# A change to a kernel

A Trainium2 kernel in raw Bass. Each change is traced through the code before it is run; then its result is given, and at the end why.

## The inputs

From the reference program:

~~~python
D_MODEL = 1024
BATCH = 1
SEQ = 1024
DEPTH = 1
N_MIXERS = 3
NORM_EPS = 1e-6
POOL_WINDOWS = (2, 4, 8, 16)
POOL_GROUPS = len(POOL_WINDOWS)
POOL_CH = D_MODEL // POOL_GROUPS
SCONV_WIDTH = 3
SSM_EXPAND = 2
SSM_D_INNER = SSM_EXPAND * D_MODEL
SSM_HEAD_DIM = 64
SSM_HEADS = SSM_D_INNER // SSM_HEAD_DIM
SSM_GROUPS = 4
SSM_STATE = 128
SSM_CONV_WIDTH = 4
SSM_CHUNK = 128
SSM_CONV_DIM = SSM_D_INNER + 2 * SSM_GROUPS * SSM_STATE
SSM_IN_DIM = SSM_D_INNER + SSM_CONV_DIM + SSM_HEADS
MOE_GROUPS = 4
MOE_EXPERTS_PER_GROUP = 8
MOE_EXPERTS = MOE_GROUPS * MOE_EXPERTS_PER_GROUP
MOE_TOP_K = 2
MOE_D_FF = 512
MOE_BLOCK = 128
N_POOL_LAYERS = len(range(0, DEPTH, N_MIXERS))
N_SCONV_LAYERS = len(range(1, DEPTH, N_MIXERS))
N_SSM_LAYERS = len(range(2, DEPTH, N_MIXERS))
kernel_name = "hybrid_pool_conv_ssd_hmoe"
_drawn_inputs = setup_inputs
def setup_inputs(seed: int = 0) -> dict:
    key = jax.random.key(seed)
    ks = jax.random.split(key, 24)
    f32 = jnp.float32
    d = D_MODEL
    def nrm(k, shape, fan_in):
        return jax.random.normal(k, shape, f32) * (fan_in ** -0.5)
    def gain(k, shape):
        return 1.0 + 0.05 * jax.random.normal(k, shape, f32)
    dt0 = jnp.exp(jax.random.uniform(ks[13], (N_SSM_LAYERS, SSM_HEADS), f32)
                  * (np.log(0.1) - np.log(0.001)) + np.log(0.001))
    dt_bias = dt0 + jnp.log(-jnp.expm1(-dt0))
    a_log = jnp.log(jax.random.uniform(ks[14], (N_SSM_LAYERS, SSM_HEADS), f32, 1.0, 16.0))
    return {
        "x": jax.random.normal(ks[0], (BATCH, SEQ, d), f32),
        "norm_mix": gain(ks[1], (DEPTH, d)),
        "norm_ffn": gain(ks[2], (DEPTH, d)),
        "norm_final": gain(ks[3], (d,)),
        "pool_w": nrm(ks[4], (N_POOL_LAYERS, POOL_GROUPS, POOL_CH, POOL_CH), POOL_CH),
        "pool_scale": gain(ks[5], (N_POOL_LAYERS, d)),
        "sconv_in_w": nrm(ks[6], (N_SCONV_LAYERS, d, 3 * d), d),
        "sconv_taps": nrm(ks[7], (N_SCONV_LAYERS, SCONV_WIDTH, d), SCONV_WIDTH),
        "sconv_out_w": nrm(ks[8], (N_SCONV_LAYERS, d, d), d),
        "ssm_in_w": nrm(ks[9], (N_SSM_LAYERS, d, SSM_IN_DIM), d),
        "ssm_conv_w": nrm(ks[10], (N_SSM_LAYERS, SSM_CONV_WIDTH, SSM_CONV_DIM), SSM_CONV_WIDTH),
        "ssm_conv_b": 0.01 * jax.random.normal(ks[11], (N_SSM_LAYERS, SSM_CONV_DIM), f32),
        "ssm_dt_bias": dt_bias,
        "ssm_a_log": a_log,
        "ssm_d": gain(ks[12], (N_SSM_LAYERS, SSM_HEADS)),
        "ssm_norm_w": gain(ks[15], (N_SSM_LAYERS, SSM_D_INNER)),
        "ssm_out_w": nrm(ks[16], (N_SSM_LAYERS, SSM_D_INNER, d), SSM_D_INNER),
        "router_group_w": nrm(ks[17], (DEPTH, d, MOE_GROUPS), d),
        "router_group_b": 0.01 * jax.random.normal(ks[18], (DEPTH, MOE_GROUPS), f32),
        "router_expert_w": nrm(ks[19], (DEPTH, d, MOE_EXPERTS), d),
        "router_expert_b": 0.01 * jax.random.normal(ks[20], (DEPTH, MOE_EXPERTS), f32),
        "expert_w_gu": nrm(ks[21], (DEPTH, MOE_EXPERTS, d, 2 * MOE_D_FF), d),
        "expert_w_down": nrm(ks[22], (DEPTH, MOE_EXPERTS, MOE_D_FF, d), MOE_D_FF),
    }
def setup_inputs(seed=0):
    import zlib
    import numpy as np
    out = dict(_drawn_inputs(seed))
    spreads = {}
    factors = {'router_group_b': 3.305, 'router_expert_b': 4.576}
    for name, (base, spread) in spreads.items():
        noise = np.random.default_rng([zlib.crc32(name.encode()), seed]).standard_normal(out[name].shape)
        drawn = base * np.exp(spread * noise) if base else spread * noise
        out[name] = __import__('jax').numpy.asarray(drawn.astype(out[name].dtype))
    for name, factor in factors.items():
        out[name] = (out[name] * factor).astype(out[name].dtype)
    return out
~~~

## The kernel

This version passes the check below. Parts that the changes do not touch are left out, as marked.

~~~python
from contextlib import ExitStack
import numpy as np
import concourse.bass as bass
from concourse import mybir
def hybrid_pool_moe(nc, x, norm_mix, norm_ffn, norm_final, pool_w, pool_scale,
                    w_rg, b_rg, w_re, b_re, w_gu, w_down, out):
    f32, f32r, bf16, f16 = mybir.dt.float32, mybir.dt.float32r, mybir.dt.bfloat16, mybir.dt.float16
    i32, u32 = mybir.dt.int32, mybir.dt.uint32
    ALU, ACT, AX = mybir.AluOpType, mybir.ActivationFunctionType, mybir.AxisListType.X
    P = 128
    TOKENS, D = x.shape[1], x.shape[2]
    TILES = TOKENS // P
# ... lines 13 to 16 left out
    E = w_re.shape[2]
    NJ = E // NG
    NL = NG + E
    K = 2
    F = w_down.shape[2]
    KD, KF = D // P, F // P
    N = 512
    OVERFLOW, MORE = K * TOKENS // P + 2, TOKENS // P - 1
    BLOCKS = E + OVERFLOW + 1
# ... lines 26 to 32 stand in the diff
    SMALLS = (LAST_SMALL - FIRST_SMALL) // EVERY + 1
    HEAD = 4
# ... lines 35 to 41 stand in the diff
    x_rows = x[0]
    out_rows = out[0]
    normed = nc.dram_tensor("normed", [TOKENS, D], f32).ap()
    total = nc.dram_tensor("total", [TOKENS, D], f32).ap()
    ctx = ExitStack()
    with ctx:
        def sem(name):
            return ctx.enter_context(nc.semaphore(name))
        KB = 1024
        ARENA = 204 * KB
        base = (nc.sbuf_base + 31) // 32 * 32
        ctx.enter_context(nc.sbuf_tensor("arena", [P, ARENA // 4], f32))
        def at(name, shape, dt, offset):
            return nc.alloc_sbuf_tensor_at(name, shape, dt, offset=base + offset)
        def small(name, shape, dt):
            return ctx.enter_context(nc.sbuf_tensor(name, shape, dt))
        SLOT = 4 * PAIR
        raw = [at(f"raw{q}", [P, PAIR], f32, q * SLOT) for q in range(RAW)]
        w_lo = [at(f"w_lo{q}", [P, PAIR], f32r, q * SLOT) for q in range(RAW)]
        HI = RAW * SLOT
# ... lines 62 to 69 stand in the diff
        MIX, RES, RW = MIX_SLOT * SLOT, RES_SLOT * SLOT, RW_SLOT * SLOT
        res = at("res", [P, TILES, D], f32, RES)
# ... lines 72 to 82 stand in the diff
        raw_of, hi_of, raw_free, hi_free, raw_loads = [], [], [], [], []
        in_raw, in_hi, loads = [-1] * RAW, [-1] * SPLIT, [0] * RAW
# ... lines 85 to 90 stand in the diff
            raw_free.append(in_raw[r] + 1)
            hi_free.append(in_hi[h] + 1)
# ... lines 93 to 101 stand in the diff
        XS = 3
        xs = [at(f"xs{n}", [P, XS, D], bf16, HI + n * XS * 2 * KB) for n in range(3)]
        x_rest = at("x_rest", [P, D], f32, HI + 3 * XS * 2 * KB)
        pw_hi = at("pw_hi", [P, KD, 2 * P], f32r, MIX)
        pw_lo = at("pw_lo", [P, KD, 2 * P], f32r, MIX + 8 * KB)
        pt_hi = [at(f"pt_hi{n}", [P, KD, P], f32r, where) for n, where in enumerate((MIX + 16 * KB, WORK + 28 * KB))]
        pt_lo = [at(f"pt_lo{n}", [P, KD, P], f32r, where) for n, where in enumerate((MIX + 20 * KB, NFIN))]
        nx = at("nx", [P, 2, D], f32, WORK)
        band0 = at("band0", [P, NG, P], bf16, WORK)
        nxT = at("nxT", [P, 2, KD, P], f32, WORK + 8 * KB)
        band = at("band", [P, NG, P], bf16, WORK + 16 * KB)
        halo = at("halo", [P, NG, HALO], bf16, WORK + 18 * KB)
        wr = at("wr", [P, KD, NL], f32, WORK + 18 * KB + 256)
        tri = at("tri", [P, P], bf16, WORK + 19 * KB + 512)
        ones = at("ones", [P, P], bf16, WORK + 19 * KB + 768)
        iota_p = at("iota_p", [P, P], bf16, WORK + 20 * KB)
        iota_b = at("iota_b", [P, NJ], f32, WORK + 20 * KB + 256)
        nf_cols = at("nf_cols", [P, KD], f32, WORK + 19 * KB + 384)
        token_of = at("token_of", [P, K * TILES], f32, WORK + 20 * KB + 448)
        junk = at("junk", [P, D], bf16, WORK + 22 * KB)
        nf_all = at("nf_all", [P, D], f32, WORK + 24 * KB)
        pw_in = at("pw_in", [P, KD, 2 * P], f32, RW)
        pw = at("pw", [P, KD, 2 * P], f32, RW + 8 * KB)
        sc_row = at("sc_row", [1, D], f32, RW + 16 * KB)
        ones_row = at("ones_row", [1, P], f32, RW + 20 * KB)
        nm_rows = at("nm_rows", [KD, P], f32, RW + 22 * KB + 768)
        wr_g = at("wr_g", [P, KD * NG], f32, WORK + 4 * KB)
        wr_e = at("wr_e", [P, KD * E], f32, WORK + 4 * KB + 128)
# ... lines 130 to 148 left out
        room(WORK + 28 * KB, WORK + 32 * KB)
        is_row = tmp("is_row", [KT, P], bf16)
        room(WORK + 20 * KB + 576, WORK + 22 * KB)
# ... lines 152 to 164 left out
        room(NFIN, NFIN + 4 * KB)
# ... lines 166 to 169 left out
        room(WORK + 12 * KB, WORK + 16 * KB)
        key = tmp("key", [E])
# ... lines 172 to 177 left out
        room(WORK + 28 * KB, WORK + 32 * KB)
        both = tmp("both", [2 * E])
        both_turned = tmp("both_turned", [P])
        x0_hi = at("x0_hi", [P, KD, P], f32r, WORK + 24 * KB)
        x0_lo = at("x0_lo", [P, KD, P], f32r, WORK + 20 * KB)
        BINS = OVERFLOW + 1
        PAD = E // 2
        room(6 * SLOT, 12 * SLOT)
# ... lines 186 to 220 left out
        src_now = small("src_now", [P, XG], i32)
# ... lines 222 to 228 left out
        PT, PY, NXT, LG, MISC, SLOTS = bank(0, 2), bank(2, 2), bank(4, 2), bank(6), bank(7), bank(0)
        GU, Y, XT, HT = bank(0, 2), bank(2, 2), bank(4, 2), bank(6)
# ... lines 231 to 234 left out
        BOTH_SMALL = MISC[0:H, 8 * E:8 * E + 2 * SMALLS].rearrange("p (n c) -> p n c", n=2)
# ... lines 236 to 294 left out
        summed = sem("summed")
# ... lines 296 to 304 left out
        raw_in = [sem(f"raw_in{i}") for i in range(RAW)]
        hi_done = sem("hi_done")
        lo_done = sem("lo_done")
        pair_used = sem("pair_used")
        idx_now = sem("idx_now")
        gathered = [sem(f"gathered{i}") for i in range(XG)]
        gate_put = sem("gate_put")
        x_turned = sem("x_turned")
        x_hi_done = sem("x_hi_done")
        x_split = sem("x_split")
        silu_done = sem("silu_done")
        hid_made = sem("hid_made")
        hid_turned = sem("hid_turned")
# ... lines 318 to 324 left out
        late_in = [sem(f"late_in{k}") for k in range(LATE)]
# ... lines 326 to 333 left out
        def expert(s):
            swapped = {0: E - 1, E - 1: 0, 3 * NJ - 1: E - LATE, E - LATE: 3 * NJ - 1}
            return swapped.get(s, s) if isinstance(s, int) else s
        def is_small(s0):
            return FIRST_SMALL <= s0 <= LAST_SMALL and (s0 - FIRST_SMALL) % EVERY == 0
        def small_turn(q0, turn):
            return turn + (q0 - FIRST_SMALL) // EVERY
        def pair(s, j):
            if isinstance(s, int) and s == 0:
                return j
            if isinstance(s, int) and s == E:
                return PER_STEP * E - (PER_STEP - GU_PAIRS) + (j - GU_PAIRS)
            return s * PER_STEP + (j - (PER_STEP - GU_PAIRS))
        def raw_at(s0, j):
# ... lines 348 to 354 stand in the diff
            return min(4, 2 + max(0, s - (E - LATE - 1)))
        def pw_low(eng, h):
            half = slice(h * KD // 2, (h + 1) * KD // 2)
            eng.tensor_tensor(pw_lo[:, half, :], pw[:, half, :], pw_hi[:, half, :].bitcast(f32),
                              ALU.subtract).then_inc(pw_split, 1)
        def bc(ap, axis, shape):
            return ap.unsqueeze(axis).to_broadcast(shape)
        def by_k(ap):
            return ap.rearrange("p (k i) -> p k i", k=K)
        def landed(q, turn):
            return raw_loads[q]
        def parts(s0):
            return [j for j in range(PER_STEP) if (j < GU_PAIRS or s0 > 0) and (j >= GU_PAIRS or s0 < E)]
        def main_steps(step):
            for s in range(E + 1):
                step(s, s, 0)
        def h_split_at(s0):
            return GU_PAIRS if s0 == 1 else 2
        def place(m):
            s, j = next((s, j) for s in range(FREE_STEP, E + 1) for j in parts(s) if pair(s, j) == m)
            return s, s, j
        def up_to(following, one, s, n):
            while following[0] < min(start(s) + n, MAIN):
# ... lines 378 to 384 stand in the diff
        def _(sp):
            def load_x(i):
                sp.dma_start(res[:, i, :], x_rows[i * P:(i + 1) * P, :]).then_inc(x_in[i], 16)
            load_x(0)
            sp.dma_start(nm_rows[:], norm_mix.rearrange("a (j p) -> (a j) p", p=P)).then_inc(nm_in, 16)
            sp.dma_start(sc_row[:], pool_scale).then_inc(scale_in, 16)
            sp.dma_start(pw_in[:], pool_w[0].rearrange("g (j p) d -> p (g j) d", p=P)).then_inc(mix_w_in, 16)
            load_x(1)
            load_x(2)
            sp.dma_start(nf_all[:], norm_ffn.to_broadcast([P, D])).then_inc(nf_in, 16)
# ... lines 395 to 401 left out
            def load(s, s0, j, e):
# ... lines 403 to 405 left out
                sp.dma_start(raw[q][:], src[bass.ds(e, 1), :, c * PAIR:(c + 1) * PAIR]
                             .rearrange("a p n -> (a p) n")).then_inc(raw_in[q], 16)
            def expert_of(s):
                if isinstance(s, int) and not HEAD <= s < HEAD + RANKED:
# ... lines 410 to 412 left out
            def step(s, s0, turn):
                if s0 == HEAD:
# ... lines 415 to 417 left out
                for j in parts(s0):
                    if isinstance(s, int) and pair(s, j) == RW_SLOT:
                        sp.wait_ge(pw_split, 2)
                    if isinstance(s, int) and RES_SLOT <= pair(s, j) < MIX_SLOT:
                        for i in (2 * (pair(s, j) - RES_SLOT), 2 * (pair(s, j) - RES_SLOT) + 1):
                            sp.wait_ge(res_made, i + 1)
                            sp.dma_start(total[i * P:(i + 1) * P, :], res[:, i, :])\
                                .then_inc(res_stored, 16)
                        sp.wait_ge(nx_made, i + 1)
                        sp.wait_ge(nx_turned, i + 1)
# ... lines 428 to 434 stand in the diff
                    elif not (isinstance(s, int) and pair(s, j) < RAW):
                        sp.wait_ge(pair_used, pair(s, j) - RAW + 1)
                    before = pair(s0, j) - FLIGHT
                    if before >= 0:
# ... lines 439 to 445 stand in the diff
            n = sp.value_load(n_over[0:1, 0:1], min_val=0, max_val=OVERFLOW)
            def finish(turn):
                for i in range(TILES):
                    sp.wait_ge(pair_used, end_free[i // 2])
                    sp.dma_start(end_tile(i), total[i * P:(i + 1) * P, :]).then_inc(y_in[i], 16)
                for i in range(TILES):
                    sp.wait_ge(out_made, turn * TILES + i + 1)
                    sp.dma_start(out_rows[i * P:(i + 1) * P, :], end_tile(i)).then_inc(out_stored, 16)
            sp.wait_ge(y_stored, 16 * (E - LATE))
            finish(0)
            with sp.If(n):
                sp.wait_ge(out_stored, 16 * TILES)
                sp.wait_ge(late_stored, 16 * LATE)
                sp.wait_ge(over_listed, 1)
                sp.wait_ge(pair_used, MAIN)
                with sp.Fori(0, n) as v:
                    e = sp.value_load(over_e[0:1, bass.ds(v, 1)], min_val=0, max_val=E - 1)
                    for j in range(PER_STEP):
                        sp.wait_ge(pair_used, v * PER_STEP + (MAIN - PER_STEP + j + 1))
                        src = gu_rows if j < GU_PAIRS else dn_rows
                        c = j if j < GU_PAIRS else j - GU_PAIRS
                        sp.dma_start(raw[j][:], src[bass.ds(e, 1), :, c * PAIR:(c + 1) * PAIR]
                                     .rearrange("a p n -> (a p) n")).then_inc(raw_in[j], 16)
                sp.wait_ge(y_stored, n * 16 + 16 * E)
                sp.wait_ge(pair_used, n * PER_STEP + MAIN)
# ... lines 471 to 473 left out
            sp.wait_ge(late_stored, 16 * LATE)
        @block.gpsimd
        def _(pool):
# ... lines 477 to 509 left out
            def slot_ranks(where):
                nc.gpsimd.iota(where, [[1, 4], [4, 8], [32, 2], [H, 2]], base=0, channel_multiplier=0,
# ... lines 512 to 527 left out
            fixed = [expert(p) for p in range(HEAD)] + [expert(p) for p in range(E - LATE, E)]
            for n, e in enumerate(fixed):
                nc.gpsimd.memset(key_base[:, e:e + 1], float(STATIC * (n + 1)))
            runs = want[:, HEAD:HEAD + EVERY * SMALLS].rearrange("p (i u) -> p i u", u=EVERY)
            nc.gpsimd.iota(want[:, 0:HEAD], [[1, HEAD]], base=RANKED, channel_multiplier=0,
# ... lines 533 to 537 left out
            nc.gpsimd.memset(want[:, E - LATE - 1:E - LATE], float(RANKED - 1))
            nc.gpsimd.iota(want[:, E - LATE:E], [[1, LATE]], base=RANKED + HEAD, channel_multiplier=0,
                           allow_small_or_imprecise_dtypes=True)
            nc.gpsimd.tensor_scalar(apart[:, 0:1], e_col[:], float(E), float(STATIC), ALU.is_ge, ALU.mult)
            nc.gpsimd.tensor_scalar(apart[:, 1:2], e_col[:], float(E), float(STATIC), ALU.is_lt, ALU.mult)
            nc.gpsimd.tensor_tensor(eye2[:], ident[:, 0:E], ident[:, E:2 * E], ALU.add).then_inc(sort_consts, 1)
# ... lines 544 to 555 left out
            def gather_rows(g, rows, most, slots=P):
                pool.indirect_dma_start(
                    out=xg[0:slots, g, :], out_offset=None, in_=normed[:, :],
# ... lines 559 to 564 left out
            def scatter_rows(rows, most, slots=P):
                pool.indirect_dma_start(
                    out=total[:, :], out_offset=bass.IndirectOffsetOnAxis(ap=rows[0:slots].bitcast(u32), axis=0),
                    in_=ysb[0:slots, :], in_offset=None, bounds_check=most, oob_is_err=False,
                    compute_op=ALU.add).then_inc(y_stored, 16)
# ... lines 570 to 579 left out
            def scatter(s):
                pool.wait_ge(y_stored, s * 16)
                pool.wait_ge(y_copied, s + 1)
                scatter_rows(src_all[:, column(s)], TOKENS - 1, H if is_small(s) else P)
# ... lines 584 to 589 left out
            for s in range(XG):
                gather_rows(s, src_all[:, column(expert(s))], TOKENS - 1)
            def step(s, s0, turn):
# ... lines 593 to 595 left out
                if s < E - XG:
                    pool.wait_ge(x_turned, s + 1)
                    if s == 0:
                        gather(XG, 0, 1, src_all[:, column(expert(XG))])
                    else:
                        gather_rows(s % XG, src_all[:, column(s + XG)], TOKENS - 1, H if is_small(s + XG) else P)
                if 1 < s <= E - LATE:
                    scatter(s - 1)
            main_steps(step)
            pool.wait_ge(over_made, 1)
            n = pool.value_load(n_over[0:1, 0:1], min_val=0, max_val=OVERFLOW)
# ... lines 607 to 612 stand in the diff
                                        bounds_check=TOKENS - 1, oob_is_err=False).then_inc(late_in[k], 16)
            pool.wait_ge(out_stored, 16 * TILES)
            for k in range(LATE):
                pool.wait_ge(late_made, k + 1)
                pool.indirect_dma_start(out=out_rows[:, :], out_offset=late_rows(k), in_=late_tile(k),
                                        in_offset=None, bounds_check=TOKENS - 1, oob_is_err=False)\
                    .then_inc(late_stored, 16)
            with pool.If(n):
                pool.wait_ge(late_stored, 16 * LATE)
                pool.wait_ge(pair_used, MAIN)
                pool.wait_ge(y_copied, E - IN_BANKS)
                for k, kept in enumerate((ysb[:], kept_y[0][:], kept_y[1][:])):
                    if k > 0:
                        pool.wait_ge(late_kept, k)
                    pool.indirect_dma_start(out=total[:, :], out_offset=late_rows(k), in_=kept, in_offset=None,
                                            bounds_check=TOKENS - 1, oob_is_err=False,
                                            compute_op=ALU.add).then_inc(y_stored, 16)
                    pool.wait_ge(y_stored, 16 * (E - LATE + k + 1))
# ... lines 631 to 644 left out
        def _(act):
            chain = [0]
            def sum_squares(where, rows, i, sums):
                chain[0] += 1
                nc.scalar.activation(where, rows, ACT.Square, accum_out=sums[:, i:i + 1])\
                    .then_inc(act_step, 1)
            def root(i, sums, roots):
                act.wait_ge(act_step, chain[0])
                return nc.scalar.activation(roots[:, i:i + 1], sums[:, i:i + 1], ACT.Sqrt,
                                            scale=1.0 / D, bias=eps[:])
            def root_mean_square(where, rows, i, sums, roots):
                sum_squares(where, rows, i, sums)
                return root(i, sums, roots)
# ... lines 658 to 684 left out
            def router_exps():
# ... lines 686 to 689 left out
                nc.scalar.activation(warm[:, 1:2], eps[:], ACT.Silu)
            def split_pair(s, s0, j, turn=0):
                q = raw_at(s0, j)
                act.wait_ge(raw_in[q], landed(pair(s0, j), turn))
                if isinstance(s, int) and s >= FREE_STEP:
                    act.wait_ge(pair_used, hi_free[pair(s, j)])
                elif not (isinstance(s, int) and pair(s, j) < SPLIT):
                    act.wait_ge(pair_used, pair(s, j) - SPLIT + 1)
# ... lines 698 to 735 left out
            def split_x_block(s, few=False):
                act.wait_ge(x_turned, s + 1)
                if few:
                    nc.scalar.activation(x_hi[:, :, 0:H], XT.rearrange("p (k t) -> p k t", k=KD)[:, :, 0:H],
# ... lines 740 to 743 left out
            def copy_lower(s, gu_end):
                act.wait_ge(pair_used, gu_end)
                act.wait_ge(hid_made, s)
                nc.scalar.activation(lower[0:H, :], GU[H:P, :], ACT.Copy).then_inc(lower_copied, 1)
# ... lines 748 to 750 left out
                    act.wait_ge(turned, 1)
                    nc.scalar.activation(x0_hi[:, half, :].rearrange("p k t -> p (k t)"),
                                         XT[:, h * N:(h + 1) * N], ACT.Copy).then_inc(split, 1)
            def silu_block(s, gu_end, gu=GU):
                act.wait_ge(pair_used, gu_end)
                if not (isinstance(s, int) and s == 0):
                    act.wait_ge(hid_made, s)
                nc.scalar.activation(silu[:], gu[:, 0:F], ACT.Silu).then_inc(silu_done, 1)
# ... lines 759 to 765 stand in the diff
                    act.wait_ge(pair_used, dn_end)
                nc.scalar.activation(hi[:].rearrange("p k t -> p (k t)"), turned, ACT.Copy)\
                    .then_inc(h_hi_done, 1)
            def copy_y(gates, dn_end, stored, y=Y):
                act.wait_ge(pair_used, dn_end)
                if stored is not None:
                    act.wait_ge(y_stored, stored * 16)
                nc.scalar.activation(ysb[:], y, ACT.Identity, scale=gates).then_inc(y_copied, 1)
# ... lines 774 to 778 left out
            def early_step(s):
                for j in parts(s):
# ... lines 781 to 790 left out
                    if s >= 1 and j == h_split_at(s):
                        split_h_block(s - 1, None if s == 1 else pair(s - 1, PER_STEP - 1) + 1)
# ... lines 793 to 803 left out
            def step(s, s0, turn):
# ... lines 805 to 809 left out
                if s == E:
                    act.wait_ge(pair_used, end_free[TILES // 2])
                    for i in range(3):
                        final_square(i, 0)
                    nc.scalar.activation(warm[:, 1:2], eps[:], ACT.Silu)
                if is_small(s - 1):
# ... lines 816 to 818 left out
                    silu_of_sums(s - 1, small_turn(s - 1, 0))
                else:
                    silu_block(s - 1, start(s - 1) + GU_PAIRS)
                    if s < E:
                        split_x_block(s, is_small(s))
                up_to(split_next, split_pair, s, n + 2)
                if s == E:
                    final_square(3, 0)
                    split_h_block(s - 1, end_free[TILES // 2], hi=h2_hi)
# ... lines 828 to 831 left out
                if s == E - 1:
                    up_to(split_next, split_pair, s, 2 * PER_STEP)
                    act.wait_ge(pair_used, start(s))
                    act.wait_ge(y_stored, 16 * (E - LATE))
                    col = E - LATE
                    nc.scalar.activation(ysb[:], Y, ACT.Identity, scale=gate_all[:, col:col + 1])\
                        .then_inc(y_copied, 1)
            def final_square(i, turn):
                act.wait_ge(y_in[i], 16 * (turn + 1))
                root_mean_square(end_junk[:], end_tile(i), i, ss, rs).then_inc(squares3, 1)
            split_next = [FIRST]
# ... lines 843 to 850 left out
            for k in range(LATE):
                late_squares(k)
            with act.If(n):
                act.wait_ge(pair_used, MAIN)
                for k, y in enumerate((Y, GU)):
# ... lines 856 to 858 left out
                with act.Fori(0, n) as v:
                    first = v * PER_STEP + MAIN
                    def over_pair(j):
                        act.wait_ge(raw_in[j], v * 16 + 16 * (loads[j] + 1))
                        act.wait_ge(pair_used, first + (j - SPLIT + 1))
                        nc.scalar.activation(w_hi[:, j % SPLIT, :], raw[j][:], ACT.Copy)\
# ... lines 865 to 870 left out
                    for j in range(GU_PAIRS, PER_STEP):
                        over_pair(j)
                    act.wait_ge(gate_put, v + 2)
                    copy_y(gate_now[:], first + PER_STEP, v + E, y=OVER_Y)
# ... lines 875 to 877 left out
        def _(dve):
# ... lines 879 to 887 left out
            def make_rest(i):
# ... lines 889 to 891 left out
                V.scalar_tensor_tensor(x_rest[:], res[:, i, :], rs[:, i:i + 1], xs[0][:, i % XS, :],
                                       ALU.mult, ALU.subtract).then_inc(rest_made, 1)
# ... lines 894 to 906 left out
            for g, w in enumerate(WINDOWS):
                last = V.tensor_scalar(short0[:, g:g + 1], count0[:, g:g + 1], -1.0, float(w), ALU.mult, ALU.add)
            link(last)
            scale_x(0)
            for g, w in enumerate(WINDOWS):
                V.scalar_tensor_tensor(band0[:, g, :], ident[:], short0[:, g:g + 1], band[:, g, :],
                                       ALU.mult, ALU.add)
            make_rest(0)
            dve.wait_ge(nm_turned, 1)
            for g, w in enumerate(WINDOWS):
                last = V.tensor_scalar(nm[:, 2 * g:2 * g + 2], MISC[:, 2 * g:2 * g + 2], 1.0 / w, None,
                                       ALU.mult)
            link(last)
            def make_pool_w(h):
                for c in range(h * KD // 2, (h + 1) * KD // 2):
                    g = c // 2
                    last = V.scalar_tensor_tensor(pw[:, c, :], pw_in[:, c, :], nm[:, c:c + 1],
                                                  PY[:, g * 2 * P:(g + 1) * 2 * P], ALU.mult, ALU.mult)
# ... lines 925 to 938 left out
            for g, w in enumerate(WINDOWS):
                last = V.tensor_scalar(fix0[:, g:g + 1], fix0[:, g:g + 1], float(w), None, ALU.mult)
            link(last)
            split_rest(1)
            def add_mixed(i):
                dve.wait_ge(mixed, i + 1)
                if i == 0:
                    for g in range(NG):
                        c = slice(g * 2 * P, (g + 1) * 2 * P)
                        last = V.scalar_tensor_tensor(res[:, i, c], PY[:, c], fix0[:, g:g + 1],
                                                      res[:, i, c], ALU.mult, ALU.add)
                else:
                    last = V.tensor_tensor(res[:, i, :], PY, res[:, i, :], ALU.add)
                last.then_inc(res_made, 1)
            def norm_2(m):
# ... lines 954 to 957 left out
                V.scalar_tensor_tensor(nx[:, m % 2, :], res[:, m, :], rs2[:, m:m + 1], nf_all[:],
                                       ALU.mult, ALU.mult).then_inc(nx_made, 1)
            def low_pair(s, s0, j):
                q = raw_at(s0, j)
                dve.wait_ge(hi_done, pair(s, j) + 1)
                V.tensor_tensor(w_lo[q][:], raw[q][:], hi_at(s0, j).bitcast(f32), ALU.subtract)\
                    .then_inc(lo_done, 1)
            def take_logits(i0, i1, last_bank):
                n = i1 - i0
                i = slice(i0, i1)
                sums = last_bank[:, 0:n * NL].rearrange("p (i e) -> p i e", e=NL)
                dve.wait_ge(logits_done, i1)
                link(V.tensor_tensor(logit[:, i, :], sums, bc(rs2[:, i], 2, [P, n, NL]), ALU.mult))
                link(V.tensor_tensor(logit[:, i, :], logit[:, i, :], bc(bias[:], 1, [P, n, NL]), ALU.add))
            def choose(i0, i1):
# ... lines 973 to 979 left out
                def first_max(onehot, src, top, scratch, count, shape):
                    link(V.tensor_reduce(top, src, AX, ALU.max))
                    link(V.tensor_tensor(scratch, src, bc(top, 2, shape), ALU.is_lt))
                    link(V.scalar_tensor_tensor(scratch, scratch, float(count), bc(iota_b[:, 0:count], 1, shape),
                                                ALU.mult, ALU.add))
# ... lines 985 to 987 left out
                link(V.tensor_tensor(el, el, bc(first_g[:, i, :], 3, S48), ALU.mult))
                link(V.tensor_reduce(of_group, el.rearrange("p i g j -> p i j g"), AX, ALU.add))
                link(first_max(first_e[0][:, i, :], of_group, t8[1][:, i], scratch, NJ, S8))
                V.tensor_tensor(of_k[0], bc(first_g[:, i, :], 3, S48), bc(first_e[0][:, i, :], 2, S48), ALU.mult)
                link(V.scalar_tensor_tensor(second, first_e[0][:, i, :], -3.0e38, of_group, ALU.mult, ALU.add))
                link(first_max(first_e[1][:, i, :], second, t8[4][:, i], scratch, NJ, S8))
                link(V.tensor_tensor(of_k[1], bc(first_g[:, i, :], 3, S48), bc(first_e[1][:, i, :], 2, S48), ALU.mult))
                return V.tensor_tensor(chosen[:, i, :], pick[:, 0, i, :], pick[:, 1, i, :], ALU.add)
            for i in range(TILES + 1):
# ... lines 997 to 1006 left out
                if i == 1:
                    dve.wait_ge(router_w_in, 48)
                    V.tensor_tensor(wr[:, :, 0:NG], wr_g[:].rearrange("p (k e) -> p k e", k=KD),
                                    bc(nf_cols[:], 2, [P, KD, NG]), ALU.mult)
                    V.tensor_tensor(wr[:, :, NG:NL], wr_e[:].rearrange("p (k e) -> p k e", k=KD),
                                    bc(nf_cols[:], 2, [P, KD, E]), ALU.mult).then_inc(wr_made, 1)
# ... lines 1013 to 1031 left out
            V.tensor_tensor(token_at[:], pick16, bc(token_of[:], 2, hot), ALU.mult)
            dve.wait_ge(ranked, 1)
            link(V.tensor_tensor(prod[:], pick[:],
                                 MISC[:, 0:TILES * E].rearrange("p (i e) -> p i e", e=E).unsqueeze(1)
                                 .to_broadcast([P, K, TILES, E]), ALU.mult))
            link(V.tensor_reduce(by_k(rank16[:]), prod[:], AX, ALU.add))
# ... lines 1038 to 1042 left out
            V.tensor_scalar(src_all[:, 0:E], SLOTS[:, 0:E], float(TOKENS), None, ALU.add)\
# ... lines 1044 to 1047 left out
            def sort_experts():
                rows = slice(0, 2 * E)
                dve.wait_ge(sort_consts, 1)
                link(V.scalar_tensor_tensor(key[:], counts[:], float(E), key_base[:], ALU.mult, ALU.add))
                link(V.tensor_tensor(own[rows, :], key[rows, :], eye2[rows, :], ALU.mult))
                link(V.tensor_reduce(key_col[rows, :], own[rows, :], AX, ALU.add))
                V.tensor_scalar(over_them[0:E, :], key[0:E, :], key_col[0:E, :], None, ALU.is_gt)
                link(V.tensor_scalar(under[rows, :], key[rows, :], key_col[rows, :], None, ALU.is_lt))
                link(V.tensor_reduce(place_col[rows, :], under[rows, :], AX, ALU.add))
                link(V.tensor_tensor(place_two[rows, :], apart[rows, :],
                                     place_col[rows, :].to_broadcast([2 * E, 2]), ALU.add))
# ... lines 1059 to 1061 left out
            def take_order():
                dve.wait_ge(ordered, 1)
                V.tensor_copy(order[0:1, :], ORDER[0:1, :]).then_inc(order_made, 1)
                V.tensor_scalar(extra[:], PLACES, float(SMALLS), float(H), ALU.is_lt, ALU.mult)
# ... lines 1066 to 1073 left out
            def tables_by_step():
# ... lines 1075 to 1077 left out
                small_cols = slice(FIRST_SMALL, LAST_SMALL + 1, EVERY)
                V.tensor_copy(src_all[:, 0:E], BOTH_POS[:, 0:E])
                link(V.tensor_copy(gate_all[:, 0:E], BOTH_POS[:, E:2 * E]))
                V.tensor_copy(src_all[0:H, small_cols], BOTH_SMALL[:, 0, :])
                V.tensor_copy(gate_all[0:H, small_cols], BOTH_SMALL[:, 1, :]).then_inc(pos_made, 1)
            def overflow_count():
                link(V.tensor_tensor(counts[:], counts[:], extra[:], ALU.add))
                link(V.tensor_tensor(over[:], bc(counts[:], 2, [P, E, MORE]),
                                     bc(steps7[:], 1, [P, E, MORE]), ALU.is_gt))
                link(V.tensor_reduce(n_over_f[:], over[:].rearrange("p e n -> p (e n)"), AX, ALU.add))
                V.tensor_copy(n_over[:], n_over_f[:]).then_inc(over_made, 1)
            def gates():
                dve.wait_ge(g_exp, 1)
                link(V.tensor_reduce(t8[5][:], gexp[:], AX, ALU.add))
                dve.wait_ge(e_exp, 1)
                link(V.scalar_tensor_tensor(t8[6][:], t8[3][:], 1.0, t8[5][:], ALU.add, ALU.mult))
                link(V.reciprocal(gate[:, 0:TILES], t8[6][:]))
                link(V.tensor_tensor(gate[:, TILES:KT], gate[:, 0:TILES], t8[3][:], ALU.mult))
# ... lines 1096 to 1101 left out
                for n in range(3):
                    last = V.tensor_tensor(gate_of[n][:], pick16, bc(gate_part[:, n, :], 2, hot), ALU.mult)
                last.then_inc(gate_of_made, 1)
            def overflow_tables():
# ... lines 1106 to 1114 left out
                over_link(V.tensor_reduce(run[0][:, PAD:], over_hot[:], AX, ALU.add))
                over_link(V.tensor_copy(e32[0][:], run[0][:, PAD:]))
                a, b, shift = run[0], run[1], 1
                while shift < E:
                    over_link(V.tensor_tensor(b[:, PAD:], a[:, PAD:], a[:, PAD - shift:PAD + E - shift], ALU.add))
# ... lines 1120 to 1123 left out
                over_link(V.tensor_reduce(late_n[:], late[:], AX, ALU.add))
                V.tensor_scalar(over_e[:], late_n[:], float(E - 1), None, ALU.min).then_inc(over_listed, 1)
                over_link(V.tensor_tensor(e32[1][:], ends, e32[0][:], ALU.subtract))
                over_link(V.tensor_tensor(over_prod[:], pick[:], e32[1][:].unsqueeze(1).unsqueeze(1).to_broadcast([P, K, TILES, E]),
                                     ALU.mult))
                over_link(V.tensor_reduce(by_k(k16[0][:]), over_prod[:], AX, ALU.add))
                over_link(V.tensor_tensor(over_prod[:], pick[:], extra[:].unsqueeze(1).unsqueeze(1)
                                          .to_broadcast([P, K, TILES, E]), ALU.mult))
                over_link(V.tensor_reduce(by_k(k16[3][:]), over_prod[:], AX, ALU.add))
                over_link(V.tensor_tensor(k16[3][:], k16[3][:], rank16[:], ALU.add))
# ... lines 1134 to 1138 left out
                over_link(V.tensor_tensor(k16[0][:], k16[0][:], k16[2][:], ALU.add))
                over_link(V.scalar_tensor_tensor(k16[3][:], k16[2][:], 0.0, k16[0][:], ALU.is_gt, ALU.mult))
                over_link(V.tensor_tensor(over_bin[:], bc(over_iota[:, 0:BINS], 1, bins), bc(k16[3][:], 2, bins),
                                     ALU.is_equal))
                V.tensor_tensor(over_at[:], over_bin[:], bc(over_token[:], 2, bins), ALU.mult)
                for n in range(3):
                    V.tensor_tensor(over_gate[n][:], over_bin[:], bc(gate_part[:, n, :], 2, bins), ALU.mult)
# ... lines 1146 to 1149 left out
                V.tensor_scalar(src_all[:, E:E + OVERFLOW], OVER_SLOTS[:, 1:BINS], float(TOKENS), None, ALU.add)
                V.tensor_copy(gate_all[:, E:E + OVERFLOW], OVER_GATES[:, 1:BINS]).then_inc(over_tables, 1)
            def low_x(s, few=False):
                dve.wait_ge(x_hi_done, s + 1)
                if few:
                    V.tensor_tensor(x_hi[:, :, H:P], XT.rearrange("p (k t) -> p k t", k=KD)[:, :, 0:H],
                                    x_hi[:, :, 0:H].bitcast(f32), ALU.subtract).then_inc(x_split, 1)
                    return
                V.tensor_tensor(x_lo[:].rearrange("p k t -> p (k t)"), XT,
                                x_hi[:].rearrange("p k t -> p (k t)").bitcast(f32), ALU.subtract)\
                    .then_inc(x_split, 1)
            def low_first_x():
                for h, (done, split) in enumerate(((half_x_hi_done, half_x_split), (x_hi_done, x_split))):
                    half = slice(h * KD // 2, (h + 1) * KD // 2)
                    dve.wait_ge(done, 1)
# ... lines 1165 to 1177 stand in the diff
                    dve.wait_ge(hid_turned, s)
                V.tensor_tensor(hid[:], silu[:], gu[:, F:2 * F], ALU.mult).then_inc(hid_made, 1)
            def low_h(s, turned=HT, hi=h_hi, lo=h_lo):
                dve.wait_ge(h_hi_done, s + 1)
                V.tensor_tensor(lo[:].rearrange("p k t -> p (k t)"), turned,
                                hi[:].rearrange("p k t -> p (k t)").bitcast(f32), ALU.subtract)\
                    .then_inc(h_split, 1)
            def early_step(s):
                for j in parts(s):
# ... lines 1187 to 1213 left out
            def step(s, s0, turn):
                if s < FREE_STEP:
                    early_step(s)
                    return
                n = lead(s) - 1
                up_to(low_next, low_pair, s, n)
                if s == E:
                    up_to(low_next, low_pair, s, PER_STEP)
                    dve.wait_ge(nfin_in, 16)
# ... lines 1223 to 1229 stand in the diff
                else:
                    hidden(s - 1)
                    if s < E:
                        low_x(s, is_small(s))
                up_to(low_next, low_pair, s, n + 3)
                if s == E:
                    late_add_copied()
                    final_norm(3, 0)
# ... lines 1238 to 1240 left out
            def final_norm(i, turn):
                dve.wait_ge(squares3, turn * TILES + i + 1)
                link(V.reciprocal(rs[:, i:i + 1], rs[:, i:i + 1]))
                V.scalar_tensor_tensor(end_tile(i), end_tile(i), rs[:, i:i + 1], nfin[:],
                                       ALU.mult, ALU.mult).then_inc(out_made, 1)
            def late_add_copied():
                dve.wait_ge(late_in[0], 16)
                dve.wait_ge(y_copied, E - IN_BANKS)
                V.tensor_tensor(late_tile(0), ysb[:], late_tile(0), ALU.add).then_inc(late_sum, 1)
            def late_add(k, y, dn_end):
                col = E - LATE + k
                dve.wait_ge(late_in[k], 16)
                dve.wait_ge(pair_used, dn_end)
                V.scalar_tensor_tensor(late_tile(k), y, gate_all[:, col:col + 1], late_tile(k),
                                       ALU.mult, ALU.add).then_inc(late_sum, 1)
            low_next = [FIRST]
# ... lines 1257 to 1259 left out
            def late_norm(k):
                dve.wait_ge(late_square, k + 1)
                link(V.reciprocal(rs2[:, k:k + 1], rs2[:, k:k + 1]))
                V.scalar_tensor_tensor(late_tile(k), late_tile(k), rs2[:, k:k + 1], nfin[:],
                                       ALU.mult, ALU.mult).then_inc(late_made, 1)
# ... lines 1265 to 1267 left out
            late_add(2, GU, MAIN)
            for k in range(LATE):
                late_norm(k)
            with dve.If(n):
                overflow_tables()
                with dve.Fori(0, n) as v:
                    def over_pair(j):
                        dve.wait_ge(hi_done, v * PER_STEP + (MAIN + j + 1))
                        V.tensor_tensor(w_lo[j][:], raw[j][:],
                                        w_hi[:, j % SPLIT, :].bitcast(f32), ALU.subtract)\
# ... lines 1278 to 1283 left out
                    for j in range(GU_PAIRS, PER_STEP):
# ... lines 1285 to 1288 left out
        def _(pe):
# ... lines 1290 to 1334 left out
            def logits_tile(i):
# ... lines 1336 to 1338 left out
                sums = PT[:, 0:NL] if i == TILES - 1 else LG[:, i * NL:(i + 1) * NL]
                for c in range(KD):
                    last = mm(sums, nxT[:, i % 2, c, :], wr[:, c, :],
# ... lines 1342 to 1379 left out
            def products(dst, hi, lo, j0, chunks, b_hi, b_lo):
                for c in range(2):
                    ch = j0 + c
                    for a, b in ((hi, b_hi), (hi, b_lo), (lo, b_hi)):
                        for n in range(2):
                            last = mm(dst[:, n * N:(n + 1) * N], a[:, ch, :],
                                      b[:, c * D + n * N:c * D + (n + 1) * N],
# ... lines 1387 to 1389 left out
            def few_products(dst, parts_of, j0, chunks, b_hi, b_lo):
                for c in range(2):
                    ch = j0 + c
                    for b in (b_hi, b_lo):
                        for n in range(2):
                            last = mm(dst[:, n * N:(n + 1) * N], parts_of[:, ch, :],
                                      b[:, c * D + n * N:c * D + (n + 1) * N],
# ... lines 1397 to 1405 left out
            def place_tables():
                pe.wait_ge(both_copied, 1)
                small_cols = slice(FIRST_SMALL, LAST_SMALL + 1, EVERY)
# ... lines 1409 to 1420 left out
            def turn_x(s, g, landed):
# ... lines 1422 to 1424 left out
                for c in range(KD):
                    last = nc.tensor.transpose(XT[:, c * P:(c + 1) * P],
                                               every(xg[:, g, :], KD, c), ident[:])
# ... lines 1428 to 1430 left out
            def turn_h(s, turned=HT):
                pe.wait_ge(hid_made, s + 1)
                if not (isinstance(s, int) and s == 0):
                    pe.wait_ge(h_split, s)
                for c in range(KF):
                    last = nc.tensor.transpose(turned[:, c * P:(c + 1) * P], every(hid[:], KF, c), ident[:])
                last.then_inc(hid_turned, 1)
            def gu_pair(s, j, q, b_hi, b_lo, few=False):
                if isinstance(s, int) and s == 0:
# ... lines 1440 to 1444 left out
                    products(Y, x0_hi, x0_lo, 2 * j, KD, b_hi, b_lo).then_inc(pair_used, 1)
                    return
                if j == 0:
                    pe.wait_ge(x_split, s + 1)
                    if isinstance(s, int) and is_small(s - 1):
                        pe.wait_ge(summed, small_turn(s - 1, 0) + 1)
                    elif not (isinstance(s, int) and s == 1):
                        pe.wait_ge(hid_made, s)
                pe.wait_ge(lo_done, q + 1)
                if few:
                    few_products(GU, x_hi, 2 * j, KD, b_hi, b_lo).then_inc(pair_used, 1)
                else:
                    products(GU, x_hi, x_lo, 2 * j, KD, b_hi, b_lo).then_inc(pair_used, 1)
            def dn_pair(s, j, q, b_hi, b_lo, y=Y, copied=None, hi=h_hi, lo=h_lo):
# ... lines 1459 to 1463 left out
                products(y, hi, lo, 2 * j, KF, b_hi, b_lo).then_inc(pair_used, 1)
# ... lines 1465 to 1469 left out
            def step(s, s0, turn):
                for j in parts(s0):
                    b_hi, b_lo = hi_at(s0, j), w_lo[raw_at(s0, j)][:]
                    if j < GU_PAIRS:
                        gu_pair(s, j, pair(s, j), b_hi, b_lo, is_small(s0))
                    if j == 0 and is_small(s0 - 1):
                        turn_h(s - 1)
                    if j == (GU_PAIRS // 2 - 1 if s0 == 0 else GU_PAIRS - 2) and s0 < E - 1:
                        turn_x(s + 1, (s0 + 1) % XG, turn * 16 + 16 * ((s0 + 1) // XG + 1))
                    if j >= GU_PAIRS and s0 == E:
                        dn_pair(s - 1, j - GU_PAIRS, pair(s, j), b_hi, b_lo, GU, hi=h2_hi, lo=h2_lo)
# ... lines 1481 to 1488 left out
                    if not is_small(s0) and 0 < s0 < E and j == GU_PAIRS:
# ... lines 1490 to 1493 left out
            with pe.If(n):
# ... lines 1495 to 1503 left out
                with pe.Fori(0, n) as v:
                    turn_x(v + E, 0, v * 16 + 16 * ((E - 1) // XG + 2))
                    for j in range(GU_PAIRS):
                        gu_pair(v + E, j, v * PER_STEP + (MAIN + j), w_hi[:, j % SPLIT, :], w_lo[j][:])
                    turn_h(v + E, OVER_HT)
                    for j in range(GU_PAIRS, PER_STEP):
                        dn_pair(v + E, j - GU_PAIRS, v * PER_STEP + (MAIN + j), w_hi[:, j % SPLIT, :], w_lo[j][:], OVER_Y, v + (E - IN_BANKS))
# ... lines 1511 to 1525 left out
~~~

## The check

Each version is built for the chip and then run in the instruction-level simulator with its race detector on. The run must end, and the outputs must be finite and agree with the reference within bounds. A version can fail by a data race, a semaphore race, a deadlock, NaN or inf, wrong values, a read of memory that it has not written, or a refusal by the build. The simulator fills memory that was never written with NaN and refuses most reads of bytes that still belong to an earlier tile.

## Change 1, to the kernel above

~~~diff
--- before.py
+++ after.py
@@ -26,7 +26,8 @@
     PAIR = 2 * D
     PER_STEP = (KD + KF) // 2
     GU_PAIRS = KD // 2
-    RAW, SPLIT, XG = 18, 3, 3
+    RAW, SPLIT, XG = 18, 3, 2
+    FIRST_GATHERS = 2
     FLIGHT = 4
     H = P // 2
     FIRST_SMALL, LAST_SMALL, EVERY = 5, 27, 2
@@ -35,7 +36,7 @@
     RANKED = E - HEAD - 3
     LATE, IN_BANKS = 3, 2
     FREE_STEP = HEAD
-    GIVEN = {HEAD: 2, E - 10: 2}
+    GIVEN = {HEAD: 1, E - 10: 2}
     SPARE = sum(GIVEN.values())
     gu_rows = w_gu[0].rearrange("e (p k) f -> e p (k f)", k=KD)
     dn_rows = w_down[0].rearrange("e (p k) d -> e p (k d)", k=KF)
@@ -62,8 +63,7 @@
         WORK = HI + SPLIT * SLOT
         NFIN = WORK + 32 * KB
         w_hi = at("w_hi", [P, SPLIT, PAIR], f32r, HI)
-        nfin = at("nfin", [P, D], f32, NFIN)
-        lower = at("lower", [P, D], f32, NFIN)
+        w_more = at("w_more", [P, PAIR], f32r, WORK + 28 * KB)
         MIX_SLOT = RAW - 3
         RES_SLOT = MIX_SLOT - TILES // 2
         RW_SLOT = RES_SLOT - 3
@@ -72,11 +72,13 @@
         xg = at("xg", [P, XG, D], f32, WORK)
         x_hi = at("x_hi", [P, KD, P], f32r, WORK + 12 * KB)
         x_lo = at("x_lo", [P, KD, P], f32r, WORK + 16 * KB)
+        lower = at("lower", [P, D], f32, WORK + 16 * KB)
+        sums = at("sums", [P, D], f32, WORK + 20 * KB)
         silu = at("silu", [P, F], f32, WORK + 20 * KB)
         hid = at("hid", [P, F], f32, WORK + 22 * KB)
         h_hi = at("h_hi", [P, KF, P], f32r, WORK + 24 * KB)
         h_lo = at("h_lo", [P, KF, P], f32r, WORK + 26 * KB)
-        ysb = at("ysb", [P, D], f32, WORK + 28 * KB)
+        ysb = at("ysb", [P, D], f32, WORK + 8 * KB)
         kept_y = [at(f"kept_y{k}", [P, D], f32, WORK + (12 + 4 * k) * KB) for k in range(IN_BANKS)]
         MAIN = E * PER_STEP
         FIRST = FREE_STEP * PER_STEP - (PER_STEP - GU_PAIRS)
@@ -85,6 +87,8 @@
         for m in range(MAIN):
             for _ in range(next((n for s, n in GIVEN.items() if m == s * PER_STEP - (PER_STEP - GU_PAIRS)), 0)):
                 in_hi.append(in_raw.pop())
+            if m == FIRST:
+                in_hi.insert(SPLIT, -1)
             r, h = (in_raw.index(min(in_raw)), in_hi.index(min(in_hi))) if m >= FIRST else (m % RAW, m % SPLIT)
             raw_of.append(r)
             hi_of.append(h)
@@ -93,9 +97,14 @@
             loads[r] += 1
             raw_loads.append(16 * loads[r])
             in_raw[r], in_hi[h] = m, m
-        end_raw = sorted(range(RAW - SPARE), key=lambda r: in_raw[r])[:TILES // 2 + 1]
+        by_age = sorted(range(RAW - SPARE), key=lambda r: in_raw[r])
+        end_n = next(r for r in by_age[TILES // 2:] if r >= PER_STEP)
+        end_h = next(r for r in by_age[TILES // 2:] if r != end_n)
+        end_raw = by_age[:TILES // 2] + [end_h, end_n]
         end_free = [in_raw[r] + 1 for r in end_raw]
-        END_H = end_raw[TILES // 2]
+        END_H, END_N = end_raw[TILES // 2:]
+        nfin = at("nfin", [P, D], f32, END_N * SLOT)
+        last_late = at("last_late", [P, D], f32, END_N * SLOT + 4 * KB)
         h2_hi = at("h2_hi", [P, KF, P], f32r, END_H * SLOT)
         h2_lo = at("h2_lo", [P, KF, P], f32r, END_H * SLOT + 2 * KB)
         end_junk = at("end_junk", [P, D], bf16, END_H * SLOT + 4 * KB)
@@ -348,7 +357,7 @@
             return raw_of[pair(s0, j)]
         def hi_at(s0, j):
             h = hi_of[pair(s0, j)]
-            return w_hi[:, h, :] if h < SPLIT else w_lo[RAW - 1 - (h - SPLIT)][:]
+            return w_hi[:, h, :] if h < SPLIT else w_more[:] if h == SPLIT else w_lo[RAW - 1 - (h - SPLIT - 1)][:]
         def start(s):
             return s * PER_STEP - (PER_STEP - GU_PAIRS)
         def lead(s):
@@ -378,7 +387,7 @@
                 one(*place(following[0]))
                 following[0] += 1
         def late_tile(k):
-            return xg[:, (E - LATE + k) % XG, :]
+            return xg[:, (E - LATE + k) % XG, :] if k < XG else last_late[:]
         def end_tile(i):
             return raw[end_raw[i // 2]][:, (i % 2) * D:(i % 2 + 1) * D]
         @block.sync
@@ -428,7 +437,7 @@
                         sp.wait_ge(res_stored, 16 * (i + 1))
                     if isinstance(s, int) and pair(s, j) == MIX_SLOT:
                         sp.wait_ge(mixed, TILES)
-                        for g in range(XG - 1):
+                        for g in range(FIRST_GATHERS):
                             sp.wait_ge(gathered[g], 16)
                     if isinstance(s, int) and s >= FREE_STEP:
                         sp.wait_ge(pair_used, raw_free[pair(s, j)])
@@ -439,7 +448,7 @@
                         sp.wait_ge(raw_in[raw_of[before]], landed(before, turn))
                     load(s, s0, j, e_up if j < GU_PAIRS else e_down)
             main_steps(step)
-            sp.wait_ge(hid_made, LAST_SMALL + 1)
+            sp.wait_ge(pair_used, end_free[TILES // 2 + 1])
             sp.dma_start(nfin[:], norm_final.rearrange("(a d) -> a d", a=1).to_broadcast([P, D]))\
                 .then_inc(nfin_in, 16)
             sp.wait_ge(over_made, 1)
@@ -607,6 +616,7 @@
             def late_rows(k):
                 return bass.IndirectOffsetOnAxis(ap=src_all[:, column(E - LATE + k)].bitcast(u32), axis=0)
             pool.wait_ge(x_turned, E)
+            pool.wait_ge(pair_used, end_free[TILES // 2 + 1])
             pool.wait_ge(y_stored, 16 * (E - LATE))
             for k in range(LATE):
                 pool.indirect_dma_start(out=late_tile(k), out_offset=None, in_=total[:, :], in_offset=late_rows(k),
@@ -759,7 +769,7 @@
             def silu_of_sums(s, turn):
                 act.wait_ge(summed, turn + 1)
                 act.wait_ge(hid_made, s)
-                nc.scalar.activation(silu[0:H, :], lower[0:H, 0:F], ACT.Silu).then_inc(silu_done, 1)
+                nc.scalar.activation(silu[0:H, :], sums[0:H, 0:F], ACT.Silu).then_inc(silu_done, 1)
             def split_h_block(s, dn_end, turned=HT, hi=h_hi):
                 act.wait_ge(hid_turned, s + 1)
                 if dn_end is not None:
@@ -1165,13 +1175,14 @@
                     V.tensor_tensor(x0_lo[:, half, :].rearrange("p k t -> p (k t)"), XT[:, h * N:(h + 1) * N],
                                     x0_hi[:, half, :].rearrange("p k t -> p (k t)").bitcast(f32), ALU.subtract)\
                         .then_inc(split, 1)
-            def add_lower(turn):
+            def add_lower(s, turn):
                 dve.wait_ge(lower_copied, turn + 1)
-                V.tensor_tensor(lower[0:H, :], GU[0:H, :], lower[0:H, :], ALU.add).then_inc(summed, 1)
+                dve.wait_ge(hid_turned, s)
+                V.tensor_tensor(sums[0:H, :], GU[0:H, :], lower[0:H, :], ALU.add).then_inc(summed, 1)
             def hidden_of_sums(s):
                 dve.wait_ge(silu_done, s + 1)
                 dve.wait_ge(hid_turned, s)
-                V.tensor_tensor(hid[0:H, :], silu[0:H, :], lower[0:H, F:2 * F], ALU.mult).then_inc(hid_made, 1)
+                V.tensor_tensor(hid[0:H, :], silu[0:H, :], sums[0:H, F:2 * F], ALU.mult).then_inc(hid_made, 1)
             def hidden(s, gu=GU):
                 dve.wait_ge(silu_done, s + 1)
                 if not (isinstance(s, int) and s == 0):
@@ -1223,7 +1234,7 @@
                     for i in range(3):
                         final_norm(i, 0)
                 if is_small(s - 1):
-                    add_lower(small_turn(s - 1, 0))
+                    add_lower(s - 1, small_turn(s - 1, 0))
                     low_x(s)
                     up_to(low_next, low_pair, s, n + 1)
                     hidden_of_sums(s - 1)
~~~

### Trace

1. The diff, in order.
 - Constants: `XG` 3 to 2, new `FIRST_GATHERS = 2`, `GIVEN[HEAD]` 2 to 1.
 - `w_more` is placed at WORK+28 KB; `nfin` and `lower` leave NFIN.
 - `lower` goes to WORK+16 KB, new `sums` to WORK+20 KB, `ysb` to WORK+8 KB.
 - The slot planner inserts one hi entry at `FIRST`. `END_N`, `nfin` and `last_late` come from a freed raw slot.
 - `hi_at` knows slot 3 as `w_more`; `late_tile(2)` is `last_late`.
 - SP waits on `FIRST_GATHERS` gathers and waits on `pair_used` before loading nfin; Pool gains the same wait.
 - Silu and hid of small blocks use `sums`; `add_lower` gains a wait on `hid_turned`.

2. Space. SLOT is 8 KB, so HI = 144 KB, WORK = 168 KB and NFIN = 200 KB. `w_more` spans 196 to 204 KB, or bytes 200704 to 208896. ARENA is 204*1024 = 208896, so it ends exactly at the limit. xg takes WORK+0..8, ysb 8..12, x_hi 12..16, x_lo and lower 16..20, sums 20..24 (silu 20..22, hid 22..24), h_hi 24..26, h_lo 26..28, w_more 28..36. The arena does not grow.

3. Planner, first trips. FIRST = 4*6-2 = 22. At m=22 raw slots 0..3 hold 18..21, and 4..17 hold 4..17. One pop moves slot 17 (value 17) to the end of in_hi, giving [21,19,20,17]. The insert at 3 gives [21,19,20,-1,17]. Index 4 maps to `w_lo[RAW-1-(4-3-1)]` = w_lo[17], the popped slot. The choice is h=3 (`w_more`), with hi_free 0, and r=4, with raw_free 5. At m=130 the pops give slots 16 and 15 as indices 5 and 6, which map to w_lo[16] and w_lo[15]. The mapping holds.

4. Does hi_free 0 leave `w_more` unordered against the old temporaries? ACT writes it first in step 4. Earlier on that queue, the split of pair 21 waited for `pair_used >= 19`. pt_hi[1] and pt_lo[1] were read by PE before any pair. The old ysb sat on 28..32, so the copy of an early Y block already overwrote `is_row` and `both`. The temporaries in NFIN..NFIN+4 KB are in lines 166 to 169, left out, and their previous overwriter was `copy_lower(5)`. Their last reader is not printed, so no failure follows from the printed lines, though this is a residual risk.

5. Gathers with XG=2. Start: blocks 0 and 1 go into slots 0 and 1, each gathered to 16. At s=0 block 2 goes to slot 0 after x_turned 1, with column expert(2)=2. At s=1 the gather takes `column(s + XG)` = 3, where block 4 was taken before. `expert(3)` is 3, so the by-step column and the by-expert column name the same expert. At s=29 block 31 goes to slot 1. PE waits 16*((s0+1)//2+1): block 2 waits 32, block 31 waits 256, which is the 16th gather of slot 1. The overflow wait is 16*(31//2+2)=272, the 17th of slot 0, matching blocks 0,2,..,30. Counts close.

6. Can gather 3 deadlock on the sorted tables? PE needs it at step 2, j=2. The wait on the tables is in lines 593 to 595 and the place of `place_tables` in lines 1481 to 1488, all left out. A circular wait would need `place_tables` after that point in PE order; the printed lines do not show it.

7. ysb at WORK+8 KB. The former occupants are nxT (read by the router matmuls before pair 0) and xg slot 2, which is gone. The first copy waits for a later `pair_used`, and TensorE matmuls complete in order by the Trainium skill's "TensorE: Matmul & The Clock Gate". Scatter and overflow waits on `y_stored` are unchanged. Closed.

8. lower over x_lo. For small block 5, `few` puts both parts into x_hi, so x_lo is idle. `copy_lower(5)` waits `pair_used` at the end of its gate products, past block 4's reads of x_lo. In DVE step 6 `add_lower` reads lower, then `low_x(6)` writes x_lo on the same queue. `copy_lower(7)` waits for block 7's products, after block 6's. Step 28, for block 27, is the same.

9. sums over silu and hid. `add_lower(5, 0)` waits `hid_turned >= 5`, meaning turns 0..4 are complete, so block 4's hid is free; silu of block 4 was read by DVE's own earlier `hidden(4)`. Rows 0..63 are written. Silu reads sums[:,0:512] and writes the same addresses elementwise after `summed`; hid multiplies sums[:,512:1024] onto itself after `silu_done`. Full overlap at equal indices in a two-input op is consistent. Can the new wait hang? turn_h(4) belongs to PE step 4, ahead of block 4's down products, and needs nothing from `add_lower(5)`. Closed.

10. Planner, end. Until 129, slot = (m-18)%17, so slot 9 holds 129. From 130, slot = (m-120)%15, so 191 is in slot 11, 177 in 12, 179 in 14, 180 in 0, 186 in 6. by_age = 12,13,14,0,1,..,11. End tiles take 12,13,14,0; END_N = 6 (free at 187); END_H = 1 (free at 182).

11. Does the later nfin load hang the tail? SP waits 187 before the y_in loads, and ACT at s=E waits for y_in. ACT's step 31 has run `up_to(..., 2 * PER_STEP)`, splitting all pairs to 191. DVE lowers them all before `nfin_in`. Pair 186 is step 31, j=2, needing x_split and hid_made from DVE step 31. Neither depends on nfin, so PE reaches 187. Pool's new wait meets the same value; its scatters are ahead of it.

12. Late tiles. k=0 uses xg[1], k=1 xg[0], k=2 slot 6 upper half. x_turned 32 and `pair_used` 187 free them. nfin takes the lower half, so they are disjoint.

13. Overflow. Does nfin survive? Slot 6 avoids raw[0..5], but `room(6 * SLOT, 12 * SLOT)` comes right after BINS and PAD and so appears to hold the overflow temporaries. Writing them inside `If(n)` would overwrite nfin before a second `final_norm`. This matters only for n > 0: a count above 128, or above 64 among the 12 smallest ranked experts. The mean is 2048/32 = 64 and those twelve lie below about the median of 25, so n = 0 is plausible but not certain. If taken, the run fails the check.

14. Weighing. No certain fault is found in the main path. The riskiest new access there is ACT's first write of `w_more` at pair 22, closed for 28..32 KB by the earlier ysb use and for NFIN only by unseen lines. The conditional fault is nfin in slot 6 under overflow. The forecast is a pass, with a failure from the overflow path as the leading alternative.

Verdict before the run: it passes the check (chance of passing: 66 in 100).

### Result

The version failed with a data race.

~~~text
RaceCondition: Single-core race (core 0)
WRITE(x_lo_90) without proper synchronization with prior op READ(lower_91) which is DVE instruction #228, but this WRITE is only synchronized with DVE instructions through #223.
Prior Instruction I-4199 : DVE TensorTensor wait:S[hid_turned]>=5 out=[dt.float32@sums_92_set:[[1024, 64], [1, 1024]]] in=[dt.float32@psum_set:[[4096, 64], [1, 1024]], dt.float32@lower_91_set:[[1024, 64], [1, 1024]]] op=AluOpType.add  update:S[summed]++1
Current Instruction I-4201 : DVE TensorTensor wait:S[x_hi_done]>=7 out=[dt.float32r@x_lo_90_set:[[1024, 128], [1, 1024]]] in=[dt.float32@psum_set+2048:[[4096, 128], [1, 1024]], dt.float32@x_hi_89_set:[[1024, 128], [1, 1024]]] op=AluOpType.subtract  update:S[x_split]++1
~~~

## Trying a fix

Step 8 reached the pair of accesses but closed it by queue order. READ(lower_91), DVE #228, is `add_lower` for block 5, with `hid_turned` 5; WRITE(x_lo_90) is `low_x(6)`, with `x_hi_done` 7. Known completion reaches only #223. Moving `lower` to WORK+16 KB set it off; a wait on `summed` is missing.

~~~diff
--- before.py
+++ after.py
@@ -1180,4 +1180,5 @@
                 dve.wait_ge(hid_turned, s)
                 V.tensor_tensor(sums[0:H, :], GU[0:H, :], lower[0:H, :], ALU.add).then_inc(summed, 1)
+                dve.wait_ge(summed, turn + 1)
             def hidden_of_sums(s):
                 dve.wait_ge(silu_done, s + 1)
~~~

Each `add_lower` adds one to `summed`, so the wait for `turn + 1` proves its read of `lower` complete before `low_x` writes `x_lo`. It waits only for an instruction already issued, so it adds no cycle, and no space changes. Reuse of `silu` and `hid` is ordered by `hid_turned` and `hid_made`. Unprinted readers of the bytes under `w_more`, and `nfin` in slot 6 if overflow occurs, remain the risks; a pass is likelier. Chance of passing: 77 in 100.

The patched version passed the check.

The run confirms that waiting for `summed` right after `add_lower` closes the race; the patched version was not run on a chip. The wait cures the fault and keeps every part of the change. The risks named for `w_more` and `nfin` rest on left-out lines, and the result does not say whether the overflow path ran.

## Why change 1 failed

The deciding rule comes from the message: VectorE's queue order alone does not order a write after an earlier read of the same bytes. Before the change `lower` stood at `NFIN`, apart from `x_lo`, so the two instructions shared no bytes and needed no wait between them.

Harm on a chip is unclear. The Trainium skill's "VectorE: DVE Perf Modes" reports stale same-engine reads after writes, and says an instruction that is not held can start before the pipe empties. The fault here is a write after a read, so those stale reads do not settle what this pair would do on silicon.

The trace in hindsight. Step 8 visited the exact pair and closed it with "then `low_x(6)` writes x_lo on the same queue". It took queue order for completion order and did not ask which semaphore reports that the read is done. The printed `dve.wait_ge(x_hi_done, s + 1)` waits for ACT's x split, and the message shows that this wait does not cover the read.

Step 9 leans on "DVE's own earlier `hidden(4)`" in the same way. Its conclusion holds for another reason: `hid_turned >= 5` follows `turn_h(4)`, which waited for `hid_made`.

Step 13's conditional fault rests on what `room(6 * SLOT, 12 * SLOT)` holds, which is left out. The patched version keeps `nfin` in slot 6 and passes, but the result does not say whether the overflow path ran, so the point stays open. Step 14 ranked `w_more` as the riskiest access and missed the reported one.

To carry over. When a change gives two buffers the same bytes, look for a semaphore wait, direct or through a chain of waits, that shows the last use of one to be complete before the first write of the other, even if both instructions are neighbours on VectorE's queue.
